# A change to a kernel

A Trainium2 kernel in raw Bass. Each change is traced through the code before it is run; then its result is given, and at the end why.

## The inputs

From the reference program:

~~~python
D_MODEL = 1024
BATCH = 1
SEQ = 1024
DEPTH = 1
HEAD_DIM = 64
SWA_HEADS = 8
SWA_KV_HEADS = 2
SWA_WINDOW = 128
DSA_HEADS = 8
DSA_KV_RANK = 128
IDX_HEADS = 8
IDX_DIM = 64
IDX_TOPK_MAX = 256
DSA_QBLOCK = 128
REL_BUCKETS = 32
REL_MAX_DIST = 128
N_SELF_HEADS = SWA_HEADS + DSA_HEADS
MEM_LEN = 256
MEM_HEADS = 4
MEM_HEAD_DIM = D_MODEL // MEM_HEADS
D_FF = 4 * D_MODEL
DN_ALPHA = (2.0 * DEPTH) ** 0.25
DN_BETA = (8.0 * DEPTH) ** -0.25
LN_EPS = 1e-5
NEG_INF = -1e30
IN_SPLITS = (SWA_HEADS * HEAD_DIM,
             SWA_KV_HEADS * HEAD_DIM,
             SWA_KV_HEADS * HEAD_DIM,
             DSA_HEADS * HEAD_DIM,
             DSA_KV_RANK,
             IDX_HEADS * IDX_DIM,
             IDX_DIM,
             IDX_HEADS)
D_IN = sum(IN_SPLITS)
MIX_WIDTH = (SWA_HEADS + DSA_HEADS) * HEAD_DIM
GRID_W = 64
CTX_LEN = 256
N_MIXERS = 2
M_HEADS = 4
M_DV = D_MODEL // M_HEADS
M_DK = M_DV // 2
M_CHUNK = 128
F_GROUPS = 8
F_GROUP_DIM = D_MODEL // F_GROUPS
def setup_inputs(seed=0):
    out = dict(first_inputs(seed))
    for name, value in second_inputs(seed + 1).items():
        if name != "x":
            out[name + "_2"] = value
    return out
def setup_inputs(seed=0):
    import zlib
    import numpy as np
    out = dict(_drawn_inputs(seed))
    spreads = {}
    factors = {'b_in': 4.199,
     'swa_sinks': 22.079,
     'dsa_kv_norm_g': 6.282,
     'idx_k_ln_g': 5.163,
     'idx_k_ln_b': 8.0,
     'b_o': 2.748,
     'xa_bq': 52.223,
     'xa_bkv': 4.273,
     'xa_bo': 2.711,
     'b_up': 3.939,
     'b_down': 2.961,
     'ffn_conv_b_2': 7.803}
    for name, (base, spread) in spreads.items():
        noise = np.random.default_rng([zlib.crc32(name.encode()), seed]).standard_normal(out[name].shape)
        drawn = base * np.exp(spread * noise) if base else spread * noise
        out[name] = __import__('jax').numpy.asarray(drawn.astype(out[name].dtype))
    for name, factor in factors.items():
        out[name] = (out[name] * factor).astype(out[name].dtype)
    return out
~~~

## The kernel

This version passes the check below. Parts that the changes do not touch are left out, as marked.

~~~python
from contextlib import ExitStack
import numpy as np
import concourse.bass as bass
from concourse import mybir
F32 = mybir.dt.float32
F32R = mybir.dt.float32r
BF16 = mybir.dt.bfloat16
I32 = mybir.dt.int32
ALU = mybir.AluOpType
ACT = mybir.ActivationFunctionType
AX = mybir.AxisListType
P = 128
D = 1024
T = 1024
NT = T // P
# ... lines 16 to 29 left out
ALPHA = 2.0 ** 0.25
# ... lines 31 to 63 left out
def picking(n):
    return 0 <= n < NT and ORDER[n] >= 2
ADA_SLOTS = [(-1, i) for i in (1, 3, 5, 7)] + [(0, i) for i in range(NH)] + [(n, i) for n in range(1, 7) for i in (4, 5)]
def pick_rounds(n, i):
    g = NH * n + i + NH
    if g < len(FIRST_ROUNDS):
        a = sum(FIRST_ROUNDS[:g])
        return 1, a, a + (FIRST_ROUNDS[g] + 1) // 2, a + FIRST_ROUNDS[g]
    m, r = (n + 2, 0) if i == NH - 1 else (n + 1, 4 * i + 4)
    return (m, r, r + 2, r + 4) if picking(m) else None
def shared_jobs(n, i):
# ... lines 75 to 87 left out
    if k >= 2 and picking(k):
# ... lines 89 to 116 left out
def build_program(nc, I, out):
    with ExitStack() as ctx:
# ... lines 119 to 130 left out
        XR, XR_r = sb_twice("x_rows", [P, NT, D])
        XT, XT_r = sb_twice("x_cols", [P, KC, T])
        WB, WB_r = zip(*[sb_twice(f"weights{i}", [P, KC, BW]) for i in range(2)])
        MSK = nc.alloc_sbuf_tensor_at("mask_rows", [P, 2, T], BF16, offset=nc.sbuf_base - 4 * KC * BW)
        Q, Q_r = sb_twice("wide", [P, 8, T])
        ROW = sb("rows", [P, 3, D])
# ... lines 137 to 149 left out
        PSf = PS[:, :, :].rearrange("p a b -> p (a b)")
        def view(base, at, shape):
            n = int(np.prod(shape))
            v = base[:, at:at + n]
            if len(shape) == 1:
                return v
            if len(shape) == 2:
                return v.rearrange("p (a b) -> p a b", a=shape[0])
            return v.rearrange("p (a b c) -> p a b c", a=shape[0], b=shape[1])
        def over_last(v, n):
            return v.unsqueeze(2).to_broadcast([v.shape[0], v.shape[1], n])
        def over_mid(v, n):
            return v.unsqueeze(1).to_broadcast([v.shape[0], n, v.shape[1]])
        XTf = XT[:, :, :].rearrange("p a b -> p (a b)")
        XRf = XR[:, :, :].rearrange("p a b -> p (a b)")
        Qf = Q[:, :, :].rearrange("p a b -> p (a b)")
        ROWf = ROW[:, :, :].rearrange("p a b -> p (a b)")
        stf = st[:, :, :].rearrange("p a b -> p (a b)")
        iqT = view(R, 0, (4, T))
        kaT = view(R, 4096, (2, T))
        ikT = view(R, 6144, (T,))
        cT = view(R, 7168, (T,))
        cR = view(R, 8192, (NT, RANK))
        misc = view(R, 9216, (NT, MISC))
        SB = view(EX, 0, (NH, 2 * P))
        LG = view(R, 11840, (2, T))
        PT = view(R, 13888, (16, P))
        RL = view(EX, 2048, (2, T))
# ... lines 178 to 183 stand in the diff
        cnt, need, side, begun, edge, limit, over = [ROWf[:, 2848 + i:2849 + i] for i in range(7)]
        limit_i, over_i = limit.bitcast(I32), over.bitcast(I32)
        QL = view(XTf, 7168, (NH, P))
        WB1f = WB[1][:, :, :].rearrange("p a b -> p (a b)")
        WB0f = WB[0][:, :, :].rearrange("p a b -> p (a b)")
        PS_T = view(WB1f, T, (2, 4, P))
        modr = view(WB1f, 2 * T, (2, 3, ADA_Q))
        adaw = view(WB0f, 0, (2, KC, ADA_W))
        wuk = view(ROWf, 0, (NH, DH))
        wukT = view(ROWf, 512, (4, P))
        wuv = view(ROWf, 1024, (NH, DH))
        mrow = view(ROWf, 1536, (MISC,))
        kvg = view(ROWf, 1864, (RANK,))
        ikg = view(ROWf, 1992, (2, DH))
        far = view(ROWf, 2120, (NH,))
        sink = view(ROWf, 2128, (NH,))
        mx = view(ROWf, 2136, (NH,))
        nm = view(ROWf, 2144, (NH,))
        den = view(ROWf, 2152, (NH,))
        sd = view(ROWf, 2160, (NH,))
        es = view(ROWf, 2168, (NH,))
        nmd = view(ROWf, 2248, (NH,))
        dend = view(ROWf, 2256, (NH,))
        iwt = view(ROWf, 2184, (NT, NH))
        hot = view(R, 15024, (2, N_BIAS))
        cx = sb("cond", [P, KC, 2])
        relb = view(R, 11840, (2 * NH,))
        vb = view(R, 11904, (2, N_BIAS))
# ... lines 212 to 225 left out
        X_HI = XT_r
        X_LO1 = Q_r
        X_LO2 = [view(v, 0, (KC, BW)) for v in (EX_r[:, :], XR_r[:, :, :].rearrange("p a b -> p (a b)"))]
        H_HI = view(R_r, 0, (4, T))
        H_LO = view(R_r, 4096, (4, T))
        X_LO3 = view(R_r, 0, (KC, T))
        X_LO0 = [view(R_r, at + k * T, (T,)) for at, ks in ((0, 4), (8192, 4)) for k in range(ks)]
        Q_HI, Q_LO = X_HI, X_LO1
# ... lines 234 to 261 left out
        li, lf, bb, uu, tmp, enm, wsr = [view(Qf, i * T, (T,)) for i in range(7)]
        ones = view(Qf, 7 * T, (P,))
        krow = view(Qf, 7 * T + BW, (BW,))
        MM = ROW[:, 0, :]
        SEL = view(ROWf, T, (2 * MH, P))
        KS = view(ROWf, 2 * T, (2, BW))
# ... lines 268 to 271 left out
        qT = view(XRf, 4 * T, (MH, T))
        kT = view(XRf, 0, (MH, T))
# ... lines 274 to 290 left out
        XN = Q
# ... lines 292 to 294 left out
        UU = view(R, 8192, (2, T))
        GG = view(R, 10240, (2, T))
        TC = view(R, 12288, (2, T))
        cw = view(R, 14336, (4, 4))
        XS = view(R, 12288, (4, BW))
        S = {}
        def s(name):
            if name not in S:
                S[name] = sem(name)
            return S[name]
# ... lines 305 to 307 left out
        rows_in, cols_in, own_dve, own_act = s("rows_in"), s("cols_in"), s("own_dve"), s("own_act")
# ... lines 309 to 352 left out
        WO0 = len(blocks)
# ... lines 354 to 411 left out
        def loaded(b):
            return 16 * sum(len(p) for i, (p, _, _) in enumerate(blocks[:b + 1]) if i % 2 == b % 2)
# ... lines 414 to 417 left out
        def _(sp):
            for t in range(NT):
                sp.dma_start(XR[:, t, :], I["x"][0, t * P:t * P + P, :]).then_inc(s(f"x_in{t}"), 16)
                if t == 1:
                    for i, v in enumerate((I["ln_emb_g"], I["ln_emb_b"])):
                        sp.dma_start(ROW[:, i, :], v.partition_broadcast(P)).then_inc(rows_in, 16)
            def load(b):
                if b >= 2:
                    sp.wait_ge(blocks[b - 2][1], blocks[b - 2][2])
                if b in fine:
                    for piece in blocks[b][0]:
                        a, z, src = piece if b < WO0 else (0, cut(WRAW[b % 2], b).shape[2], piece)
# ... lines 430 to 437 left out
                sp.dma_start(cw[:, c % 4, :], I["conv_h"][bass.ds(g * 4 + c, 1)].rearrange("a p c -> p (a c)")).then_inc(done, 16)
            for b in range(WO0):
                load(b)
                if b == 3:
                    sp.dma_start(QB_RAW.rearrange("p (k n) -> p k n", k=KC), cols_of(w_in_w, 768, 768 + HALF)).then_inc(s("qb_in"), 16)
                if b == 1:
                    sp.wait_ge(f_free, FT["vb"] + 2)
                    for g in range(2):
                        sp.dma_start(bias_d[g * NH:g * NH + NH], vb[0:NH, g, :].unsqueeze(1).to_broadcast([NH, P, N_BIAS])
                                     ).then_inc(s("vb_out"), 16)
            def mods_out(n):
                job = ("ada", 3 * n + 2)
                sp.wait_ge(u_free[U_BANK[job]], U_AT[job] + 1)
                dst = mods_d[:, ADA_N * n:ADA_N * n + ADA_N].rearrange("r (a q c) -> r a q c", a=3, q=4)
                for q in range(4):
                    sp.dma_start(dst[:, :, q, :], modr[32 * q:32 * q + 2, n % 2, :, :]).then_inc(s(f"mods_out{n % 2}"), 16)
            sp.wait_ge(f_ready, FT["qb0b"] + 2)
            for n in range(NT):
                for j in range(ADA_N // ADA_W * n, ADA_N // ADA_W * (n + 1)):
                    if j >= 2:
                        sp.wait_ge(u_ready, UJ[("ada", j - 2)] + 1)
                    sp.dma_start(adaw[:, j % 2], cols_of(I["ada_w_2"][0], ADA_W * j, ADA_W * j + ADA_W)).then_inc(s(f"ada_in{j % 2}"), 16)
                if n > 0:
                    mods_out(n - 1)
            mods_out(NT - 1)
            load(WO0)
            for j in range(2):
                sp.wait_ge(s(f"mods_out{j}"), 64 * 4)
# ... lines 466 to 471 stand in the diff
            sp.dma_start(memR, I["mem"][0].rearrange("(t p) d -> p t d", p=P)).then_inc(s("mem_in"), 16)
            sp.dma_start(vrow, I["xa_bkv"][0, D:2 * D].partition_broadcast(P)).then_inc(s("mem_in"), 16)
            for b in range(WO0 + 2, XO0 + 2):
                load(b)
            sp.wait_ge(s("x_oe"), NT)
            sp.dma_start(ctxR, I["ctx_2"][0].rearrange("(t p) d -> p t d", p=P)).then_inc(s("ctx_in"), 16)
            sp.wait_ge(s("gw_zero"), 2)
            for gi in range(2):
                for d in range(2):
                    a = 3072 + 8 * d + 4 * gi
                    sp.dma_start(GW[:, :, 64 * gi + 32 * d:64 * gi + 32 * d + 4], cols_of(m_w, a, a + 4)).then_inc(s("gw_in"), 16)
                    sp.dma_start(gb[32 * d:32 * d + 4, gi:gi + 1], I["m_in_b_2"][0, a:a + 4].rearrange("(p c) -> p c", c=1)).then_inc(s("gw_in"), 16)
            load(XO0 + 2)
            load(XO0 + 3)
            with sp.Fori(0, N_UP) as g:
                for j in range(2):
                    sp.wait_ge(t_ready, g * 16 + (TT["down"] - 8 + 8 * j))
                    sp.dma_start(WRAW[j].rearrange("p (k n) -> p k n", k=KC), I["w_up"][0][:, bass.ds(g * BW + 256 * j, 256)]
                                 .rearrange("(k p) n -> p k n", p=P)).then_inc(w_in[j], 16)
                    sp.dma_start(upb[:, j, :], I["bup_h"][bass.ds(g * 2 + j, 1)]
                                 .rearrange("a p c -> p (a c)")).then_inc(w_in[j], 16)
                for j in range(2):
                    sp.wait_ge(f_ready, g * 8 + (FT["up"] + 4 + 4 * j))
                    sp.dma_start(WRAW[j].rearrange("p (k n) -> p k n", k=4), I["w_down"][0][bass.ds(g * BW, BW), BW * j:BW * j + BW]
                                 .rearrange("(k p) n -> p k n", p=P)).then_inc(w_in[j], 16)
            load(M0)
            for t in range(NT):
                sp.wait_ge(s("ln_done"), 3 * NT + t + 1)
                sp.dma_start(x_d[:, D * t:D * t + D], XR[:, t, :]).then_inc(s(f"x_kept{t}"), 16)
# ... lines 501 to 503 left out
            for j in range(4):
# ... lines 505 to 507 left out
                sp.dma_start(OB[j % 2], I["m_in_b_2"][0, 2048 + DV * j:2304 + DV * j].partition_broadcast(P)).then_inc(s(f"wo_in{j % 2}"), 16)
# ... lines 509 to 519 left out
            for t in range(NT // 2):
                sp.wait_ge(s("x_new"), t + 1)
                sp.dma_start(x_d[:, D * t:D * t + D], XR[:, t, :]).then_inc(s("x_out2"), 16)
# ... lines 523 to 558 left out
            for t in range(NT):
                sp.wait_ge(s("x_new"), NT + t + 1)
                sp.dma_start(out[0, t * P:t * P + P, :], XR[:, t, :]).then_inc(s("out_done"), 16)
            sp.wait_ge(s("out_done"), 16 * NT)
        @block.tensor
        def _(pe):
# ... lines 565 to 608 left out
            every = slice(None)
# ... lines 610 to 612 left out
            def product_t(n0, b0, x_hi, x_lo, ready=None):
                for j in range(4):
                    w = split_weights(b0 + j)
                    for t in range(NT):
                        if j == 0 and ready:
                            ready(t)
                        product(bank_t(n0 + 8 * j + t)[:, 0:HALF], [(pair(x_hi, x_lo, every, k, slice(t * P, t * P + P)),
# ... lines 620 to 630 left out
            def turn_x0(h):
                pe.wait_ge(s("ln_done"), 4 * h + 4)
                for k in range(KC):
                    o = bank(x0_tile(KC * h + k))
                    for j in range(4):
                        m = pe.transpose(o[:, j * P:j * P + P], XR[:, 4 * h + j, k * P:k * P + P], ident[:, :])
                    m.then_inc(f_ready, 1)
            def column_tile(n, b, c, h):
                w = [cut(v[b % 2], b) for v in (WHI, WLO)]
                product(bank(n)[:, 0:BW], [(pair(*w, every, k, slice(c * P, c * P + P)), (XH0[h][:, k, :], XL0[h][:, k, :]))
# ... lines 641 to 665 left out
            for q, (k0, k1) in enumerate(MI_K):
                split_weights(MI0 + q)
                w = [cut(v[(MI0 + q) % 2], MI0 + q) for v in (WHI, WLO)]
                for t in range(NT):
                    n, at = mi_tile(t), slice(t % 4 * P, t % 4 * P + P)
# ... lines 671 to 696 left out
            for h in range(NH):
                hp = slice(DH * (h % 2), DH * (h % 2) + DH)
# ... lines 699 to 720 left out
            def window_logits(m, e):
                o, c0 = shared(("a_log", m, e)), ORDER[m]
                lo, q = max(c0 - 1, 0), slice(c0 * P, c0 * P + P)
                width, r = (c0 + 1 - lo) * P, e % 2
                hp = slice(DH * r, DH * r + DH)
                for c in (2 * (e // 2), 2 * (e // 2) + 1):
                    ins = pe.matmul(o[:, (c % 2) * 256 + 256 - width:(c % 2) * 256 + 256], lhsT=Q[hp, c, q],
# ... lines 728 to 746 left out
            def index_dots(k, h, c):
                o, hp, b = shared(("ix", k, h, c)), slice(DH * (h % 2), DH * (h % 2) + DH), ORDER[k]
# ... lines 749 to 758 left out
            def latent_query(n, r):
                o, q, hp = shared(("query", n, r)), slice(ORDER[n] * P, ORDER[n] * P + P), slice(DH * r, DH * r + DH)
                for j in range(4):
                    ins = pe.matmul(o[:, j * P:j * P + P], lhsT=wukT[hp, j, :], rhs=Q[hp, 4 + j, q], start=True, stop=True)
                ins.then_inc(u_ready, 1)
            def sparse_logits(g):
# ... lines 765 to 774 left out
                if picking(n):
                    pe.wait_ge(s("picked"), n)
                for a in range(0, L, BW):
                    z = min(L, a + BW)
                    o = PS[:, 2 * (g % 2) + a // BW, 0:z - a]
                    ins = pe.matmul(o, lhsT=QL[:, g % NH, :], rhs=cT[:, a:z], start=True, stop=not picking(n))
                    if picking(n):
# ... lines 782 to 828 left out
            product_t(TT["wo"], WO0, Q_HI, Q_LO, lambda t: pe.wait_ge(s("q_lo"), t + 1))
# ... lines 830 to 837 left out
            for j in range(2):
                gemm_f("xk", FT["xk"] + 4 * j, weights(WO0 + 4 + j), range(4), x=memT, halves=1, width=MEM)
            for j in range(2):
                gemm_t(TT["xv"] + 2 * j, weights(WO0 + 6 + j), x=memT, tiles=2)
            transposes("xt1", XR, s("ln_done"), lambda h: NT + 4 * h + 4)
            pe.wait_ge(f_free, FT["xq"])
            for j in range(2):
                for j2 in (2 * j, 2 * j + 1):
                    w = split_weights(XQ0 + j2)
                    for f in range(2):
                        for h in range(2):
                            o = bank(FT["xq"] + 4 * j2 + 2 * f + h)
                            product(o, [(pair(*w, every, k, slice(f * P, f * P + P)),
# ... lines 851 to 854 left out
            def memory_logits(i, heads):
                for h in heads:
                    for kk in range(2):
                        m = pe.matmul(PS[:, 2 * (i % 2) + h // 2, (h % 2) * MEM:(h % 2) * MEM + MEM],
                                      lhsT=Q[:, 2 * h + kk, i * P:i * P + P], rhs=xkT[:, 2 * h + kk, :],
# ... lines 860 to 888 left out
            product_t(TT["xo"], XO0, Q_HI, Q_LO)
            transposes("xt2", XR, s("ln_done"), lambda h: 2 * NT + 4 * h + 4)
            pe.wait_ge(f_free, FT["up"])
            def up1(g):
                for j in range(2):
                    pe.wait_ge(s("w_lo"), g * 4 + (F1 + 1 + j))
                    for f in range(2):
                        for h in range(2):
                            n = FT["up"] + 4 * j + 2 * f + h
                            pe.wait_ge(f_free, g * 8 + (n - 3))
                            product(PS[:, n % 4, :], [(pair(*W_UP[j], every, k, slice(f * P, f * P + P)),
                                                       pair(X_HI, X_LO1, every, k, slice(h * BW, h * BW + BW))) for k in range(KC)]
                                    ).then_inc(f_ready, 1)
            def down1(g, j, t, n):
                pe.wait_ge(t_free, g * 16 + (n - 3))
                product(PS[:, 4 + n % 4, :], [(pair(H_HI, H_LO, every, k, slice(t * P, t * P + P)),
# ... lines 905 to 1018 left out
            transposes("xtm", XR, s("xr_norm"), lambda h: 4 * h + 4)
# ... lines 1020 to 1028 left out
            for n in range(8):
# ... lines 1030 to 1032 left out
                product(bank(FT["mq"] + n)[:, 0:BW],
                        [(pair(*w, every, k, slice(f * P, f * P + P)), (XM_HI[h][:, k, :], XM_LO[:, k, h * BW:h * BW + BW]))
# ... lines 1035 to 1075 left out
            transposes("yT", Q, s("o_y"), lambda h: 1)
# ... lines 1077 to 1084 left out
            def up2_tile(o, part, h, buf):
                return product(o, [(pair(*W_UP[buf], every, k, slice(part * P, part * P + P)),
# ... lines 1087 to 1111 left out
            def terms2(t, ks, c0, buf):
                return [(pair(H_HI, H_LO, every, hidden_slot(c0 + k), slice(t * P, t * P + P)),
# ... lines 1114 to 1149 left out
        def _(act):
# ... lines 1151 to 1156 left out
            def load_rows(*rows):
                for i, v in rows:
                    act.dma_start(ROW[:, i, :], v.partition_broadcast(P)).then_inc(rows_in, 16)
# ... lines 1160 to 1166 left out
            def split_block(b):
                split(b % 2, loaded(b), width_of(b))
# ... lines 1169 to 1176 left out
            def layer_norm(i, beside=None):
                for t in range(NT + 1):
                    if t < NT:
                        tile_root(i, t)
                    if t >= 1:
                        act.wait_ge(s("ln_half"), NT * i + t)
                        act.activation(XR[:, t - 1, :], XR[:, t - 1, :], ACT.Copy, scale=rs[:, t - 1:t]).then_inc(s("ln_scaled"), 1)
# ... lines 1184 to 1205 left out
            def first_columns(t):
                if t in (3, 5):
                    split_block((t - 3) // 2)
# ... lines 1209 to 1214 left out
            for f in range(3):
                column_out(FT["qa1"] + f, "qa", Q[:, 0:4, :], f, 0)
# ... lines 1217 to 1222 left out
            act.dma_start(mrow[:, 0:P], I["b_in"][0, 640:768].partition_broadcast(P)).then_inc(s("misc_in"), 16)
            act.dma_start(mrow[:, P:2 * P], I["b_in"][0, 1280:1408].partition_broadcast(P)).then_inc(s("misc_in"), 16)
            act.dma_start(mrow[:, 2 * P:MISC], I["b_in"][0, 1920:1992].partition_broadcast(P)).then_inc(s("misc_in"), 16)
            act.dma_start(kvg, I["dsa_kv_norm_g"][0].partition_broadcast(P)).then_inc(s("misc_in"), 16)
            act.dma_start(ikg[:, 0, :], I["idx_k_ln_g"][0].partition_broadcast(P)).then_inc(s("misc_in"), 16)
            act.dma_start(ikg[:, 1, :], I["idx_k_ln_b"][0].partition_broadcast(P)).then_inc(s("misc_in"), 16)
            act.dma_start(wuk, I["dsa_w_uk"][0].rearrange("h c d -> c h d")).then_inc(s("wuk_in"), 16)
            act.dma_start(wuv, I["dsa_w_uv"][0].rearrange("h c d -> c h d")).then_inc(attn_in, 16)
            act.dma_start(sink, I["swa_sinks"][0].partition_broadcast(P)).then_inc(attn_in, 16)
            for i, (f, h) in enumerate(QA_LAST):
                column_out(FT["qa2"] + i, "qa", Q[:, 0:4, :], f, h)
                if i == 3:
                    split_block(2)
            for f in range(4):
                for h in range(2):
                    column_out(FT["iq"] + 2 * f + h, "iq", iqT, f, h)
                    if (f, h) in ((0, 1), (2, 1)):
                        split_block(3 + f // 2)
            for h in range(2):
# ... lines 1242 to 1247 left out
                if h == 0:
                    split_block(MI0)
            empty(FT["ukT"], wukT.rearrange("p a b -> p (a b)"))
            split_block(MI0 + 1)
            split_block(MI0 + 2)
# ... lines 1253 to 1255 left out
            split_block(QB0 + 1)
            root(1, 16)
            act.wait_ge(f_ready, FT["qb1"] + 4)
            for f in range(4):
                column_out(FT["qb1"] + f, "qb", Q[:, 4:8, :], f, 1)
# ... lines 1261 to 1268 left out
            for f in range(2):
                column_out(FT["qb0a"] + f, "qb", Q[:, 4:8, :], f, 0)
# ... lines 1271 to 1273 left out
            for f in range(2):
                column_out(FT["qb0b"] + f, "qb", Q[:, 4:8, :], 2 + f, 0)
# ... lines 1276 to 1282 left out
            def empty_shared(job):
# ... lines 1284 to 1292 left out
                elif kind == "a_out":
                    m, b = ORDER[job[1]], job[2]
                    ins = act.activation(Q[:, b, m * P:m * P + P], o[:, 0:P], ACT.Copy)
# ... lines 1296 to 1298 left out
                elif kind == "d_out":
                    n = ORDER[job[1]]
                    ins = act.activation(Q[:, 4:8, n * P:n * P + P], o.rearrange("p (a b) -> p a b", a=4), ACT.Copy)
# ... lines 1302 to 1321 left out
            for n, i in A_SLOTS:
# ... lines 1323 to 1326 left out
                if 0 <= g - 1 < NH * NT:
                    h, L = (g - 1) % NH, (ORDER[(g - 1) // NH] + 1) * P
                    act.wait_ge(s("d_r"), g)
                    act.activation(LG[:, h % 2, 0:L], LG[:, h % 2, 0:L], ACT.Copy, scale=dend[:, h:h + 1]).then_inc(s("d_n"), 1)
                for place in ("first", "out", "query0"):
                    job(place)
                if 0 <= g < NH * NT:
                    L = (ORDER[n] + 1) * P
                    act.wait_ge(s("d_m"), g + 1)
                    if g >= 2:
                        act.wait_ge(s("d_t"), g - 1)
                    act.activation(LG[:, g % 2, 0:L], PSf[:, 1024 * (g % 2):1024 * (g % 2) + L], ACT.Exp, bias=nmd[:, i:i + 1],
                                   accum_out=dend[:, i:i + 1]).then_inc(s("d_e"), 1)
                if 0 <= g - 1 < NH * NT:
                    h, L = (g - 1) % NH, (ORDER[(g - 1) // NH] + 1) * P
                    act.wait_ge(s("d_t"), g)
                    if g >= 3:
                        act.wait_ge(s("d_o"), g - 2)
                    act.activation(PT[:, 8 * (h % 2):8 * (h % 2) + L // P, :].rearrange("p a b -> p (a b)"),
                                   PSf[:, 2048:2048 + L], ACT.Copy).then_inc(s("d_te"), 1)
                job("ix0")
                if 0 <= g - 2 < NH * NT:
                    h, n2 = (g - 2) % NH, (g - 2) // NH
                    act.wait_ge(s("d_o"), g - 1)
                    if n2 >= 1:
                        act.wait_ge(u_ready, UJ[("d_out", n2 - 1)] + 1)
                    act.activation(OL[:, h, :], PS[:, 6, 0:P], ACT.Copy).then_inc(s("d_oe"), 1)
                for place in ("ix1", "turned", "ada", "query1"):
# ... lines 1355 to 1370 stand in the diff
                if t == 5:
                    for k in range(0, KC, 2):
                        empty(FT["memT"] + k // 2, memT[:, k:k + 2, :].rearrange("p a b -> p (a b)"))
            layer_norm(1, memory_columns)
            for f in range(KC):
                empty(FT["xk"] + f, xkT[:, f, :], bias=cols[:, COLS["xk"][0] + f:COLS["xk"][0] + f + 1], width=MEM)
            split_block(XQ0)
            empty_high("xt1", "x1_hi")
            split_block(XQ0 + 1)
            load_rows((0, I["ln2_g"][0]), (1, I["ln2_b"][0]), (2, I["xa_bo"][0]))
            for f in range(KC):
                for h in range(2):
                    empty(FT["xq"] + 2 * f + h, Q[:, f, BW * h:BW * h + BW], bias=cols[:, COLS["xq"][0] + f:COLS["xq"][0] + f + 1])
                    if 2 * f + h in (5, 9, 13):
                        split_block(XQ0 + 2 + (2 * f + h - 5) // 4)
            for i in range(NT + 1):
                if i >= 1:
                    t = i - 1
                    act.wait_ge(s("x_t"), t + 1)
                    act.activation(XPT[:, t % 2, :], PSf[:, 2048 + 1024 * (t % 2):3072 + 1024 * (t % 2)], ACT.Copy).then_inc(s("x_te"), 1)
                if i < NT:
                    act.wait_ge(s("x_m"), i + 1)
                    for h in range(XH):
                        ins = act.activation(XP[:, i % 2, h * MEM:h * MEM + MEM],
                                             PSf[:, 1024 * (i % 2) + h * MEM:1024 * (i % 2) + h * MEM + MEM], ACT.Exp,
                                             bias=xn[:, i % 2, h:h + 1], scale=XD ** -0.5, accum_out=xd[:, i % 2, h:h + 1])
                    ins.then_inc(s("x_p"), 1)
            split_block(XO0 + 1)
            root(2, 2)
            split_block(XO0 + 2)
            split_block(XO0 + 3)
            layer_norm(2)
            empty_high("xt2", "x_hi")
            load_rows((0, I["ln3_g"][0]), (1, I["ln3_b"][0]), (2, I["b_down"][0]))
# ... lines 1405 to 1422 left out
            def load_rows2(*rows):
                for dst, v in rows:
                    act.dma_start(dst, v.partition_broadcast(P)).then_inc(rows2_in, 16)
# ... lines 1426 to 1436 left out
            def gate_inputs(name, halves, width):
                act.wait_ge(s("gw_in"), 128)
                for h in range(halves):
                    n, at = FT[name] + h, slice(h * width, h * width + width)
# ... lines 1441 to 1506 left out
            split_block(MQ0)
            act.wait_ge(s("g_t"), 1)
            gates(1, T)
            act.wait_ge(s("g_c"), 1)
            for n in range(8):
# ... lines 1512 to 1515 left out
                if n in (1, 5):
                    split_block(MQ0 + 1 if n == 1 else MV0)
            gates_exp(1, T)
            for b in range(MV0 + 1, MO0):
                split_block(b)
# ... lines 1521 to 1533 left out
            split_block(MO0)
            empty_high("yT", "y_hi", scale=lambda k: cols[:, COLS["m_norm"][0] + k:COLS["m_norm"][0] + k + 1])
            for b in range(MO0 + 1, MO0 + 4):
                split_block(b)
            def new_rows(t):
                u = NT + t
                act.wait_ge(s("x_new"), t + 1)
                mark(act.activation(XN[:, t, :], XR[:, t, :], ACT.Square, accum_out=ve[:, u:u + 1]))
                settled()
                act.activation(sdv[:, u:u + 1], ve[:, u:u + 1], ACT.Sqrt, bias=eps_col, scale=1.0 / D).then_inc(s("x_sd"), 1)
            def scale_rows(t):
                act.wait_ge(s("x_rs"), t + 1)
                act.activation(XN[:, t, :], XR[:, t, :], ACT.Copy, scale=rs[:, NT + t:NT + t + 1]).then_inc(s("xn_act"), 1)
# ... lines 1547 to 1616 left out
        def _(dve):
# ... lines 1618 to 1654 left out
            def layer_norm(i, finish, beside=None):
                for t in range(NT + 1):
                    if t < NT:
                        finish(t)
                        tile_stats(t, XR[:, t, :], LN_EPS, False)
                    if t >= 1:
                        tile_rstd(i, t - 1)
                        dve.scalar_tensor_tensor(XR[:, t - 1, :], XR[:, t - 1, :], mv[:, t - 1, 0:1], ROW[:, 0, :],
                                                 ALU.subtract, ALU.mult).then_inc(s("ln_half"), 1)
# ... lines 1664 to 1666 left out
            def first_tile(t):
                if t == 1:
                    dve.wait_ge(rows_in, 32)
                dve.wait_ge(s(f"x_in{t}"), 16)
            def x0_low(i):
                h, k, n = i // KC, i % KC, x0_tile(i)
                dve.wait_ge(s("x0_hi"), i + 1)
                dve.tensor_tensor(XL0[h][:, k, :], PS[:, n % 4, :], XH0[h][:, k, :], ALU.subtract).then_inc(f_free, 1)
# ... lines 1675 to 1695 left out
            for t in range(NT):
                mark(dve.tensor_scalar(cR[:, t, :], misc[:, t, P:2 * P], rs[:, t:t + 1], None, ALU.mult))
                mark(dve.tensor_scalar(ikn[:, t, 0:DH], misc[:, t, 2 * P:2 * P + DH], mv[:, NT + t, 0:1],
                                       rs[:, NT + t:NT + t + 1], ALU.subtract, ALU.mult))
# ... lines 1700 to 1729 left out
            def pick_mask(m, w, v):
# ... lines 1731 to 1743 left out
                dve.tensor_tensor(MSK[:, m % 2, 0:w], above[:, 0:w], equal[:, 0:w], ALU.subtract).then_inc(s("picked"), 1)
# ... lines 1745 to 1765 left out
            def window_max(m):
# ... lines 1767 to 1775 left out
                dve.tensor_tensor(sd, sink, mx, ALU.subtract).then_inc(s("a_m"), 1)
# ... lines 1777 to 1798 left out
            dve.wait_ge(s("attn_in"), 16 * 7)
            mark(dve.tensor_tensor(bias[:, NH:2 * NH, :], bias[:, NH:2 * NH, :], over_last(far, 2 * P), ALU.subtract))
            settled()
            for n, i in A_SLOTS:
                g, m = NH * n + i, n + 1
                if 0 <= g < NH * NT:
                    b = ORDER[n]
                    L = (b + 1) * P
                    dve.wait_ge(s("d_l"), g + 1)
                    near = slice(max(b - 1, 0) * P, L)
                    pair = PSf[:, 1024 * (g % 2):1024 * (g % 2) + L]
                    dve.tensor_tensor(pair[:, near], pair[:, near], bias[:, NH + i, (P if b == 0 else 0):], ALU.add).then_inc(s("d_lb"), 1)
                if 0 <= g < NH * NT:
                    dve.wait_ge(s("d_lb"), g + 1)
                    dve.tensor_reduce(nmd[:, i:i + 1], pair, AX.X, ALU.max, negate=True).then_inc(s("d_m"), 1)
                if n >= 0 and picking(n + 2):
                    index_sum(n + 2, i)
                if i == 4 and 0 <= m < NT:
                    window_max(m)
                rounds = pick_rounds(n, i)
                if rounds:
                    pick(rounds[0], rounds[1], rounds[2])
                if i < 4 and 0 <= m < NT:
                    window_scores(m, i)
                if 0 <= g < NH * NT:
                    dve.wait_ge(s("d_e"), g + 1)
                    dve.reciprocal(dend[:, i:i + 1], dend[:, i:i + 1]).then_inc(s("d_r"), 1)
                if rounds:
# ... lines 1827 to 1832 stand in the diff
                    for k in range(KC):
                        n = FT[name] + KC * h + k
                        dve.wait_ge(s(sem_), KC * h + k + 1)
                        if scale is None:
                            dve.tensor_tensor(dst[k][:, v], PS[:, n % 4, :], X_HI[:, k, v], ALU.subtract).then_inc(f_free, 1)
                        else:
                            dve.scalar_tensor_tensor(dst[k][:, v], PS[:, n % 4, :], scale(k), X_HI[:, k, v], ALU.mult,
                                                     ALU.subtract).then_inc(f_free, 1)
            def residual(i, name=None):
                dve.wait_ge(rows_in, 32 + 48 * (i + 1))
                for t in range(NT):
                    if name and t % 4 == 0:
                        dve.wait_ge(f_ready, FT[name] + 2 * t + 8)
                    dve.scalar_tensor_tensor(XR[:, t, :], XR[:, t, :], ALPHA, ROW[:, 2, :], ALU.mult,
                                             ALU.add).then_inc(s("resid"), 1)
            def add_tile(name, i, j, t):
                n = TT[name] + 8 * j + t
                dve.wait_ge(s("resid"), NT * i + t + 1)
                dve.wait_ge(t_ready, n + 1)
                v = XR[:, t, HALF * j:HALF * j + HALF]
                ins = dve.tensor_tensor(v, v, PS[:, 4 + n % 4, 0:HALF], ALU.add)
# ... lines 1854 to 1860 stand in the diff
            layer_norm(1, lambda t: add_tile("wo", 0, 3, t))
            dve.wait_ge(s("mem_in"), 32)
            for j in range(2):
                for t in range(2):
                    n = TT["xv"] + 2 * j + t
                    dve.wait_ge(t_ready, n + 1)
                    dve.tensor_tensor(xv[:, t, BW * j:BW * j + BW], PS[:, 4 + n % 4, :], vrow[:, BW * j:BW * j + BW],
                                      ALU.add).then_inc(t_free, 1)
            x_low("xt1", "x1_hi", X_LO0)
            residual(1, "xt1")
            for i in range(NT + 2):
                if i < NT:
                    dve.wait_ge(s("x_s"), i + 1)
                    mark(dve.tensor_reduce(xm[:, i % 2, :], PSf[:, 1024 * (i % 2):1024 * (i % 2) + 1024]
                                           .rearrange("p (a b) -> p a b", a=XH), AX.X, ALU.max))
                    settled()
                    dve.tensor_scalar(xn[:, i % 2, :], xm[:, i % 2, :], -XD ** -0.5, None, ALU.mult).then_inc(s("x_m"), 1)
                if i >= 2:
                    t = i - 2
                    dve.wait_ge(s("x_o"), t + 1)
                    v = PSf[:, 2048 + 1024 * (t % 2):3072 + 1024 * (t % 2)].rearrange("p (a b) -> p a b", a=8)
                    q = (slice(None), slice(None), slice(t * P, t * P + P))
                    mark(dve.tensor_copy(Q_HI[q], v))
                    settled()
                    dve.tensor_tensor(Q_LO[q], v, Q_HI[q], ALU.subtract).then_inc(s("x_oe"), 1)
                if i < NT:
                    dve.wait_ge(s("x_p"), i + 1)
                    mark(dve.reciprocal(xd[:, i % 2, :], xd[:, i % 2, :]))
# ... lines 1889 to 1924 left out
            residual(2, "xt2")
            dve.wait_ge(s("resid"), 3 * NT)
            def split_hidden(g):
                for m in range(8):
                    dve.wait_ge(s("squared"), g * 8 + (m + 1))
                    at = (slice(None), m // 2, slice(BW * (m % 2), BW * (m % 2) + BW))
                    dve.tensor_copy(H_HI[at], RU[:, m % 4, :]).then_inc(s("h_hi"), 1)
                    dve.wait_ge(s("h_hi"), g * 8 + (m + 1))
                    dve.tensor_tensor(H_LO[at], RU[:, m % 4, :], H_HI[at], ALU.subtract).then_inc(s("hidden1"), 1)
            def add_down(g, m):
                dve.wait_ge(t_ready, g * 16 + (TT["down"] + m + 1))
                v = XR[:, m % 8, BW * (m // 8):BW * (m // 8) + BW]
# ... lines 1937 to 1943 left out
            def finish_down(t):
                at = TT["down"] + 16 * G
                for i, (t2, j) in enumerate(LAST_TILES):
# ... lines 1947 to 1949 left out
                    v = XR[:, t2, BW * j:BW * j + BW]
# ... lines 1951 to 1959 left out
            for t in range(NT):
                dve.wait_ge(s("ln_done"), 3 * NT + t + 1)
                stats(t, XR[:, t, :], 2)
            mean_square(NT, RMS_EPS)
            rstd(NT, 3)
            for t in range(NT):
                dve.wait_ge(s(f"x_kept{t}"), 16)
                dve.tensor_scalar(XR[:, t, :], XR[:, t, :], rs[:, t:t + 1], None, ALU.mult).then_inc(s("xr_norm"), 1)
            g = slice(0, GR)
# ... lines 1969 to 1971 left out
            def gates_abs(i, w):
# ... lines 1973 to 1975 left out
                dve.scalar_tensor_tensor(bb[g, 0:w], tmp[g, 0:w], 2.0, lf[g, 0:w], ALU.mult, ALU.subtract).then_inc(s("g_a"), 1)
            def gates_sum(i, w, steps):
                dve.wait_ge(s("g_l"), i + 1)
                mark(dve.tensor_tensor(lf[g, 0:w], tmp[g, 0:w], enm[g, 0:w], ALU.subtract))
# ... lines 1980 to 1984 left out
                mark(dve.tensor_tensor(uu[g, 0:w], li[g, 0:w], bb[g, 0:w], ALU.subtract))
# ... lines 1986 to 1990 left out
            def gates_max(steps, MM, first, last):
                for k in range(first, last, 2):
# ... lines 1993 to 1996 left out
                    for e, (c, d) in enumerate(steps[k:k + 2]):
# ... lines 1998 to 2003 left out
                        r = slice(32 * d, 32 * d + 4)
                        mark(dve.tensor_tensor(to, bb[r, last:last + 1], MM[r, last:last + 1], ALU.add))
                    settled()
            def gates_end(w, MM):
                mark(dve.tensor_tensor(tmp[g, 0:w], bb[g, 0:w], MM[g, 0:w], ALU.add))
                for d in range(2):
                    r = slice(32 * d, 32 * d + 4)
                    end = MM[r, 0:w].rearrange("p (a b) -> p a b", b=P)[:, :, (0 if d else P - 1)]
                    ins = dve.tensor_tensor(lf[r, 0:w].rearrange("p (a b) -> p a b", b=P), uu[r, 0:w].rearrange("p (a b) -> p a b", b=P),
                                            over_last(end, P), ALU.subtract)
# ... lines 2014 to 2030 left out
            def scan():
                for j, (c, d) in enumerate(X_STEPS):
# ... lines 2033 to 2061 left out
                    for h in range(MH):
                        o = Q[:, c, DV * h:DV * h + DV]
# ... lines 2064 to 2095 left out
            def head_stats(k):
                t = O_TILES[k]
                dve.wait_ge(s("m_h"), 9 + k)
                for h in range(MH):
                    mark(dve.bn_stats(st[:, MH * t + h, :], Q[:, t, DV * h:DV * h + DV]))
# ... lines 2101 to 2104 left out
                u = slice(MH * t, MH * t + MH)
# ... lines 2106 to 2108 left out
            def head_rstd(k):
                u = slice(MH * O_TILES[k], MH * O_TILES[k] + MH)
                dve.wait_ge(s("o_sd"), k + 1)
                mark(dve.reciprocal(rs[:, u], sdv[:, u]))
            def apply_gates(j):
# ... lines 2114 to 2117 left out
                for k, h in todo:
                    t = O_TILES[k]
                    v = Q[:, t, DV * h:DV * h + DV]
# ... lines 2121 to 2145 left out
            gates_abs(1, T)
            values("cv", VX, 2)
            gate_columns(2, 4, 0)
            for i, (c, d) in enumerate(CTX_STEPS):
                for h in range(MH):
                    state_step(i, d, h)
                if i == 0:
                    gates_sum(1, T, X_STEPS)
# ... lines 2154 to 2157 left out
                else:
                    gates_end(T, MM)
# ... lines 2160 to 2183 left out
            def branch_scale(i, t):
                tile_rstd(i, t)
                dve.scalar_tensor_tensor(Q[:, t, :], Q[:, t, :], rs[:, t:t + 1], ROW[:, 0, :], ALU.mult, ALU.mult).then_inc(s("b_norm"), 1)
            def copy_out(j, t):
                n, at = TT["mout"] + 8 * j + t, slice(HALF * j, HALF * j + HALF)
                dve.wait_ge(t_ready, n + 1)
                mark(dve.bn_stats(st[:, 4 * t + j, :], PS[:, 4 + n % 4, 0:HALF]))
                dve.tensor_tensor(Q[:, t, at], PS[:, 4 + n % 4, 0:HALF], ROW[:, 0, at], ALU.mult).then_inc(t_free, 1)
# ... lines 2192 to 2196 left out
            def add_gated(t):
                tile_rstd(4, t)
                dve.wait_ge(t_free, TT["mout"] + 24 + t + 1)
                dve.scalar_tensor_tensor(XR[:, t, :], Q[:, t, :], rs[:, t:t + 1], XR[:, t, :], ALU.mult, ALU.add).then_inc(s("x_new"), 1)
# ... lines 2201 to 2203 left out
            def scale_rows(t):
                dve.wait_ge(s("x_rs"), t + 1)
                dve.tensor_scalar(XN[:, t, :], XR[:, t, :], rs[:, NT + t:NT + t + 1], None, ALU.mult).then_inc(s("xn_dve"), 1)
            def split_columns(i):
# ... lines 2208 to 2215 left out
                dve.tensor_tensor(X_LO2[h][:, k, :], XS[:, i % 4, :], hi, ALU.subtract).then_inc(s("xf_lo"), 1)
# ... lines 2217 to 2246 left out
            def add_down2(g, n, t, j):
                dve.wait_ge(t_ready, g * 16 + (n + 1))
                v = Q[:, t, BW * j:BW * j + BW]
# ... lines 2250 to 2259 left out
            def split_hidden2(g, c):
# ... lines 2261 to 2264 left out
                dve.tensor_tensor(H_LO[:, at, :], TC[:, c % 2, :], H_HI[:, at, :], ALU.subtract).then_inc(s("hidden"), 1)
# ... lines 2266 to 2288 left out
            for t in range(NT + 1):
                if t < NT:
# ... lines 2291 to 2293 left out
                    tile_stats(t, Q[:, t, :], RMS_EPS, True)
# ... lines 2295 to 2297 left out
        def _(pool):
# ... lines 2299 to 2303 left out
            def low(buf, at, width=4 * BW):
                pool.wait_ge(s("w_hi"), at)
                pool.tensor_tensor(WLO[buf][:, 0:width], WRAW[buf][:, 0:width], WHI[buf][:, 0:width], ALU.subtract).then_inc(s("w_lo"), 1)
            def low_block(b):
                low(b % 2, split_count(b), width_of(b))
            def offset(i, beside=None):
                pool.wait_ge(rows_in, 32 + 48 * i)
                for t in range(NT):
                    if i < 3:
                        pool.wait_ge(s("ln_half"), NT * i + min(t + 2, NT))
                    pool.wait_ge(s("ln_scaled"), NT * i + t + 1)
                    pool.tensor_tensor(XR[:, t, :], XR[:, t, :], ROW[:, 1, :], ALU.add).then_inc(s("ln_done"), 1)
                    if beside:
                        beside(t)
            def first_low(t):
                if t in (3, 5):
                    a = P * (t // 4)
                    raw, hi, lo = (cut(v, 0)[:, :, a:a + P] for v in (WRAW[0], WHI[0], WLO[0]))
                    pool.wait_ge(s("w_hi"), 1)
                    pool.tensor_tensor(lo, raw, hi, ALU.subtract).then_inc(s("w_lo_first" if t == 3 else "w_lo"), 1)
            offset(0, first_low)
            for b in range(1, QB0):
                low_block(b)
            pool.wait_ge(s("w_hi"), split_count(QB0))
            pool.tensor_tensor(WLO[QB0 % 2][:, :], QB_RAW, WHI[QB0 % 2][:, :], ALU.subtract).then_inc(s("w_lo"), 1)
            low_block(QB0 + 1)
            def causal(m):
                pool.wait_ge(s("ix_s"), NH * m)
                v = score[:, m % 2, ORDER[m] * P:ORDER[m] * P + P]
                pool.affine_select(out=v, in_=v, compare_op=ALU.is_ge, fill=NEG, base=0,
                                   pattern=[[-1, P]], channel_multiplier=1).then_inc(s("ix_c"), 1)
            causal(1)
            for m in range(NT):
                if m >= 2 and picking(m):
                    causal(m)
                w0 = P if ORDER[m] == 0 else 0
                pool.wait_ge(s("a_d"), m + 1)
# ... lines 2341 to 2352 stand in the diff
            for b in range(XQ0, XO0 + 2):
                low_block(b)
            pool.wait_ge(s("x_oe"), NT)
            pool.memset(GW, 0.0).then_inc(s("gw_zero"), 1)
            pool.memset(gb[0:GR, :], 0.0).then_inc(s("gw_zero"), 1)
            low_block(XO0 + 2)
            low_block(XO0 + 3)
            offset(2)
            pool.wait_ge(s("x_oe"), NT)
            for i in range(4):
                pool.memset(RU[:, i, :], 0.0).then_inc(s("hidden1"), 1)
            with pool.Fori(0, N_UP) as g:
                def square(m):
                    pool.wait_ge(f_free, g * 8 + (FT["up"] + m + 1))
                    v = RU[:, m % 4, :]
                    pool.tensor_tensor(v, v, v, ALU.mult).then_inc(s("squared"), 1)
                low(0, g * 4 + (F1 + 1))
                for m in (0, 1):
                    square(m)
                low(1, g * 4 + (F1 + 2))
                for m in (2, 3, 4, 5):
                    square(m)
                low(0, g * 4 + (F1 + 3))
                for m in (6, 7):
                    square(m)
                low(1, g * 4 + (F1 + 4))
            offset(3)
            pool.wait_ge(s("ln_done"), 4 * NT)
# ... lines 2381 to 2392 left out
            for i in range(4):
                h, k = i // 2, slice(4 * (i % 2), 4 * (i % 2) + 4)
                pool.wait_ge(f_ready, FT["mg"] + h + 1)
                pool.wait_ge(s("xm_hi"), i + 1)
                v = (slice(None), k, slice(h * BW, h * BW + BW))
                pool.tensor_tensor(XM_LO[v], XT[v], XM_HI[h][:, k, :], ALU.subtract).then_inc(s("xm_lo"), 1)
            low_block(MQ0)
            pool.wait_ge(s("g_c"), 1)
            pool.wait_ge(t_free, TT["mv"])
            for i, (c, d) in enumerate(CTX_STEPS):
# ... lines 2403 to 2406 left out
                if i == 1:
                    low_block(MQ0 + 1)
            low_block(MV0)
# ... lines 2410 to 2412 left out
            for b in range(MV0 + 1, MO0):
                low_block(b)
            for t in MK_LAST:
                pool.wait_ge(f_ready if t < 4 else t_ready, m_tile(2, t) + 1)
                v = (slice(None), slice(None), slice(t * P, t * P + P))
# ... lines 2418 to 2430 left out
            def add_branch():
                for t in range(NT):
                    pool.wait_ge(s("b_norm"), t + 1)
                    pool.tensor_tensor(XR[:, t, :], XR[:, t, :], Q[:, t, :], ALU.add).then_inc(s("x_new"), 1)
            for b in range(MO0, MO0 + 4):
                low_block(b)
# ... lines 2437 to 2440 left out
            pool.tensor_tensor(WLO[1][:, :], G0_RAW, WHI[1][:, :], ALU.subtract).then_inc(s("w_lo"), 1)
# ... lines 2442 to 2446 left out
            pool.memset(Q[:, :, :], 0.0).then_inc(s("y_zero"), 1)
# ... lines 2448 to 2468 left out
def host_layout(inputs):
    a = {k: np.ascontiguousarray(v) for k, v in inputs.items() if np.asarray(v).size}
    def col(v):
        return v.reshape(-1, P).T
# ... lines 2473 to 2493 left out
def kernel(**inputs):
# ... lines 2495 to 2500 left out
    out = nc.dram_tensor("out_dram", (1, T, D), F32, kind="ExternalOutput").ap()
# ... lines 2502 to 2504 left out
~~~

## The check

Each version is built for the chip and then run in the instruction-level simulator with its race detector on. The run must end, and the outputs must be finite and agree with the reference within bounds. A version can fail by a data race, a semaphore race, a deadlock, NaN or inf, wrong values, a read of memory that it has not written, or a refusal by the build. The simulator fills memory that was never written with NaN and refuses most reads of bytes that still belong to an earlier tile. The race detector takes semaphore waits and drains, with what follows from them, as order. Queue order serves between TensorE's matmuls and transposes, except in the row-tile case below; on another engine it does not order a compute instruction's write after an earlier compute instruction's read, whatever the distance. It also counts as data races, when nothing orders them, two engines on one PSUM bank and 32-partition quadrant, reads included; two matmuls from different row tiles of one tiling mode into one bank and quadrant; and two Pool instructions in which different Q7 cores both read or both write the same 16 partitions, the cores being counted from each operand's start partition. A wait on an engine's compute instruction covers its earlier compute instructions. Most reads of SBUF or PSUM bytes last written under another tensor's name are refused, padding included.

## Change 1, to the kernel above

~~~diff
--- before.py
+++ after.py
@@ -178,6 +178,7 @@
         bias = view(XTf, 0, (16, 2 * P))
         OL = view(XTf, 4096, (NH, P))
         score = view(XTf, 5120, (2, T))
+        out_row = view(XTf, 5120, (T,))
         above = ROWf[:, 0:512].bitcast(BF16)
         equal = ROWf[:, 1536:2048].bitcast(BF16)
         order = ROWf[:, 2336:2848].bitcast(BF16)
@@ -466,6 +467,8 @@
             for i, (row, part) in enumerate(((0, 0), (0, 1), (0, 3), (0, 4), (1, 0), (1, 1))):
                 sp.dma_start(modc[:, i, :], mods_d[row, D * part:D * part + D].rearrange("(k p) -> p k", p=P),
                              allow_slow_non_contiguous=True).then_inc(s("modc_in"), 16)
+            sp.wait_ge(s("picked"), sum(map(picking, range(NT))))
+            sp.dma_start(out_row, I["b_o"][0].partition_broadcast(P)).then_inc(rows_in, 16)
             for b in U_COUNT:
                 sp.wait_ge(u_free[b], U_COUNT[b])
             load(WO0 + 1)
@@ -1355,16 +1358,17 @@
                     job(place)
                 if i == 4 and 0 <= n + 1 < NT:
                     window_exp(n + 1)
-            split_block(WO0)
+                if (n, i) == (NT - 1, 4):
+                    split_block(WO0)
             for b in U_COUNT:
                 act.wait_ge(u_free[b], U_COUNT[b])
-            load_rows((2, I["b_o"][0]), (0, I["ln1_g"][0]), (1, I["ln1_b"][0]))
+            act.wait_ge(s("resid"), NT)
             for t in range(NT):
                 act.activation(Q_HI[:, :, t * P:t * P + P], Q[:, :, t * P:t * P + P], ACT.Copy).then_inc(s("q_hi"), 1)
-                if t == 1:
-                    split_block(WO0 + 1)
+            split_block(WO0 + 1)
             for j in range(2):
                 act.wait_ge(s(f"mods_out{j}"), 64 * 4)
+            load_rows((0, I["ln1_g"][0]), (1, I["ln1_b"][0]))
             split_block(WO0 + 2)
             split_block(WO0 + 3)
             def memory_columns(t):
@@ -1827,6 +1831,14 @@
                     pick(rounds[0], rounds[2], rounds[3])
                 if i == 5 and 0 <= m < NT:
                     window_sum(m)
+                if n == NT - 1:
+                    if i == 0:
+                        dve.wait_ge(rows_in, 32 + 16)
+                    dve.scalar_tensor_tensor(XR[:, i, :], XR[:, i, :], ALPHA, out_row, ALU.mult, ALU.add).then_inc(s("resid"), 1)
+            for t in range(NT):
+                v = (slice(None), slice(None), slice(t * P, t * P + P))
+                dve.wait_ge(s("q_hi"), t + 1)
+                dve.tensor_tensor(Q_LO[v], Q[v], Q_HI[v], ALU.subtract).then_inc(s("q_lo"), 1)
             def x_low(name, sem_, dst, scale=None):
                 for h in range(2):
                     v = slice(BW * h, BW * h + BW)
@@ -1854,7 +1866,6 @@
                 ins.then_inc(t_free, 1)
                 if j == 3:
                     dve.wait_ge(t_free, n + 1)
-            residual(0)
             for j in range(3):
                 for t in range(NT):
                     add_tile("wo", 0, j, t)
@@ -2341,12 +2352,7 @@
                 for h in (0, 4):
                     pool.tensor_tensor(SB[:, h:h + 4, w0:], SB[:, h:h + 4, w0:], over_last(den[:, h:h + 4], 2 * P - w0), ALU.mult).then_inc(s("a_r"), 1)
             low_block(WO0)
-            for t in range(NT):
-                pool.wait_ge(s("q_hi"), t + 1)
-                v = (slice(None), slice(None), slice(t * P, t * P + P))
-                pool.tensor_tensor(Q_LO[v], Q[v], Q_HI[v], ALU.subtract).then_inc(s("q_lo"), 1)
-                if t == 1:
-                    low_block(WO0 + 1)
+            low_block(WO0 + 1)
             low_block(WO0 + 2)
             low_block(WO0 + 3)
             offset(1)
~~~

### Trace

1. The diff, hunk by hunk.
 - Names: `out_row = view(XTf, 5120, (T,))`, columns 5120 to 6143 of `x_cols`, over the first half of `score`.
 - SP: a wait on `picked`, then a DMA of `b_o` into `out_row`, +16 on `rows_in`.
 - ACT: `split_block(WO0)` moves into slot (7, 4). `load_rows` drops its row 2 and moves behind the `mods_out` waits. A wait `resid >= NT` is added. `split_block(WO0 + 1)` moves behind all the `Q_HI` copies.
 - DVE, slot loop: at n = 7, XR tile i is scaled and gets `out_row`, +1 `resid`. After the loop come the eight `Q_LO` subtractions.
 - DVE, later: `residual(0)` goes.
 - Pool: the `Q_LO` loop goes; the low blocks stay.

2. SP wait count. `picking(n)` needs `ORDER[n] >= 2`. PE waits `picked >= n` in `sparse_logits`, and `causal(1)` is issued first, so the picked tiles run from 1 upward. `ADA_SLOTS` uses range(1, 7), which fits six picks, if ORDER is a permutation of 0..7. The sum is then 6, and each `pick_mask` adds one. The wait can be met, since every pick precedes the n = 7 slots on DVE.

3. Does the new DMA overwrite a live `score`? The last mask ends with `.then_inc(s("picked"), 1)` on DVE, and a wait on it covers DVE's earlier instructions, `index_sum` and the picking rounds included. Pool's `causal` writes precede the picks that consume them. No later tile is picked, so no new score is formed. This suspicion closes on `sp.wait_ge(s("picked"), ...)`. The bytes are written and read under the same tensor, `x_cols`, and the broadcast fills all partitions.

4. Does slot n = 7 read `out_row` after it lands? At i = 0 DVE waits `rows_in >= 48`. SP's first two row loads gave 32, and `out_row` gives 16. ACT's next `load_rows` cannot add early, because ACT first waits `resid >= 8`, reached only after all eight DVE operations. So 48 can be met only by `out_row`, and no semaphore race arises. The eight trips read XR[:, 0..7]; tile 7 makes `resid` 8. `add_tile("wo", 0, j, t)` waits for `t + 1`, which agrees.

5. Does ACT overwrite `out_row` or `bias` in XT with `Q_HI` (XT_r) too soon? The wait `resid >= NT` covers the DVE reads of `out_row` and, in the same queue, of `bias` at n = 7. The PE readers of `OL` and `QL` sit behind the `U_COUNT` waits, which remain.

6. The moved `Q_LO` loop. DVE waits `q_hi >= t + 1`, then subtracts in place on `Q`, writing under Q_r, which is `X_LO1`. PE waits `q_lo >= t + 1` in `product_t`. ACT's copy of the same columns precedes, through `q_hi`. Both operands are SBUF tensors starting at partition 0, which suits VectorE. Earlier PE reads of Q are ordered through ACT's `u_free` waits.

7. Deadlock through the moved split? `split_block(WO0)` at slot (7, 4) needs SP's `load(WO0)`, which SP issues after `mods_out(NT - 1)`. That waits for ada job 23, placed by ADA_SLOTS' 24 entries (4 + 8 + 12) at (6, 5). ACT has passed that slot by (7, 4). SP's new wait comes behind `load(WO0)`. ACT waits on `resid`, DVE on `rows_in`, SP on `picked`: no cycle. The exact layout of WHI and WLO is left out, so overlap of the earlier split with attention buffers is not settled here.

8. Now the removed block, `residual(0)`. Its body begins `dve.wait_ge(rows_in, 32 + 48 * (i + 1))`, which is 80 for i = 0. That wait went with it. What did it protect besides row 2? ACT now issues `load_rows((0, I["ln1_g"][0]), (1, I["ln1_b"][0]))`, which takes `rows_in` from 48 to 80.

9. Who reads row 0 next? DVE `layer_norm(1, ...)` runs `scalar_tensor_tensor(XR[:, t - 1, :], XR[:, t - 1, :], mv[...], ROW[:, 0, :], ALU.subtract, ALU.mult)` from t = 1. Its printed body has no wait on `rows_in`. For layer 0 the wait sat in `first_tile` (`if t == 1: dve.wait_ge(rows_in, 32)`); for layer 2, `residual(1)` waits 128. For layer 1 the `finish` is `add_tile("wo", 0, 3, t)`, which waits only `resid`, `t_ready` and `t_free`. DVE's last printed wait on the count is 48.

10. Can another wait carry the order indirectly? DVE's `t_ready` waits depend on PE, on ACT's `split_block(WO0 + 2)` and `(WO0 + 3)`, and on Pool's low blocks. ACT issues the row DMAs before these splits, but the Trainium skill's DMA page says the order an author has is the completion semaphore. Issue on ACT's queue does not mean the row has landed, and nothing printed on ACT or PE waits on `rows_in` there.
 - Pool's `offset(1)` does wait 80, but it only consumes `ln_half`, which DVE raises with the very read in question. Its `ln_done` comes later and cannot order the first reads.
 - `mem_in` counts other DMAs and is waited on after the norm.
 - `tile_stats` and `tile_rstd` are left out. They are shared by all the `layer_norm` calls, with `tile_rstd(4, t)` in `add_gated` besides, and the explicit waits in `first_tile` and `residual` show that rows are guarded outside them.

11. Row 1 is safe through Pool's wait of 80. The write side of row 0 is also safe: earlier DVE users of `above` lie before `resid`, and PE users of `wuv` lie behind `U_COUNT`.

12. Weighing. Sizes, counts, the new buffer and the moved subtractions hold. The unguarded access is the DMA write of `ROW[:, 0, :]` against DVE's read in the second layer norm. In time the DMA probably lands well before, since four weight products intervene, so values may well be right, but the detector takes waits as order and none links the two. The forecast is a reported data race on row 0, on any schedule, with a small reserve for an unseen wait in the omitted helpers.

Verdict before the run: it fails with a data race (chance of passing: 10 in 100).

### Result

The version failed with a data race.

~~~text
RaceCondition: Single-core race (core 0)
READ(rows) without proper synchronization with prior op WRITE(rows) that updates rows_in to 64, but this READ only waited on rows_in >= 48. The prior op is SDMA packets on HWDGE queue of Activation (qActDynamicHW) engines 0,1,2,3,4,5,6,7,8,9,10,11,12,13,14,15 (#17 on engine 0).
Prior Instruction I-13840 : ACT DMACopy wait:S[mods_out1]>=256 out=[dt.float32@rows_set:[[3072, 128], [1, 1024]]] in=[dt.float32@in_ln1_g_dram_set:[[0, 128], [1, 1024]]] queue=qActDynamicHW mode=Copy oob_is_err=True cce_op=AluOpType.bypass single_packet=False ant_dge_precooked=True  update:S[rows_in]+=16
Current Instruction I-17385 : DVE TensorScalarPtr wait:S[own_dve]>=757 out=[dt.float32@x_rows_set:[[8192, 128], [1, 1024]]] in=[dt.float32@x_rows_set:[[8192, 128], [1, 1024]], dt.float32@mean_var_set:[[64, 128], [1, 1]], dt.float32@rows_set:[[3072, 128], [1, 1024]]] op0=AluOpType.subtract reverse0=False op1=AluOpType.mult reverse1=False apply_transpose=False is_tensor_scalar_addr=False is_scalar_tensor_tensor=True is_tensor_tensor_scan=False negate_second_output=False  update:S[ln_half]++1
~~~

## Trying a fix

Steps 8 to 10 found this fault. The message's ACT DMA of `in_ln1_g` takes `rows_in` to 64, while the DVE `TensorScalarPtr` reading `rows` has waited only for 48. The repair must restore the lost wait for 80, before `layer_norm(1, ...)`.

~~~diff
--- before.py
+++ after.py
@@ -1870,4 +1870,5 @@
                 for t in range(NT):
                     add_tile("wo", 0, j, t)
+            dve.wait_ge(rows_in, 32 + 48)
             layer_norm(1, lambda t: add_tile("wo", 0, 3, t))
             dve.wait_ge(s("mem_in"), 32)
~~~

The count is 32 + 16 + 32 = 80, so the wait covers both row DMAs. ACT issues them after `resid` and `mods_out`, neither of which needs this later DVE wait, so no cycle arises. The next `load_rows` follows ACT's part of the norm and cannot race with the count. The remaining risk is a second fault behind the first, in left-out aliasing of weights or rows; it weighs little, since the run got as far as the norm. Chance of passing: 90 in 100.

The patched version passed the check.

The pass confirms that the wait for 80 closes the reported race in the simulator; the patched version was not run on a chip. It cures the fault and keeps every part of the change. It stands somewhat earlier than the read needs: `layer_norm` puts the last additions and the statistics of tiles 0 and 1 before its first read of `ROW[:, 0, :]`, at t = 1, and these now wait for the row DMAs too.

## Why change 1 failed

The rule is the one on the DMA page of the Trainium skill: the order available is the completion semaphore at its full increment. Before the change, the first line of `residual(0)`, `dve.wait_ge(rows_in, 32 + 48 * (i + 1))`, gave DVE that order. A chip has no such order either, so DVE could normalise with stale bytes in row 0. How likely that is was not tested on a chip.

The trace in hindsight. Steps 8 to 10 decided it: they listed the wait that left with `residual(0)`, found what remained on DVE, and named the row 0 read. The message closes the reserve in step 12 about a wait hidden in `tile_stats` or `tile_rstd`.

Step 11 is false in "PE users of `wuv`" as a guard for row 0: `wuv` starts at 1024, so it lies in row 1. A PE operand in row 0 is `wukT`, at 512 to 1023, read by `latent_query`. Step 12's "four weight products intervene" counts too many: ACT issues the row DMAs behind `split_block(WO0 + 1)`, so only the products of `WO0 + 2` and `WO0 + 3` are held behind their issue.

Step 7 left the WHI and WLO layout open, and steps 5 and 6 rested on left-out `u_free` lines. The patched version's pass shows no race there in the simulator.

To carry over. When a helper call is deleted because its arithmetic moved elsewhere, list its waits and find every later access they covered. Here a wait for one broadcast row also guarded the other rows counted on the same semaphore.
